# A change to a kernel

A Trainium2 kernel in raw Bass. Each change is traced through the code before it is run; then its result is given, and at the end why.

## The inputs

From the reference program:

~~~python
D_MODEL = 2048
BATCH = 1
SEQ = 256
DEPTH = 2
CHUNK = 64
N_EVEN = (DEPTH + 1) // 2
N_ODD = DEPTH // 2
A_HEADS = 8
A_DK = 128
A_DV = 128
A_WIDTH = A_HEADS * A_DV
B_GROUPS = 8
B_GROUP_DIM = 128
B_WIDTH = B_GROUPS * B_GROUP_DIM
SGU_BLOCK = 128
AB_IN = 4 * A_WIDTH + 2 * B_WIDTH
AB_MIX = A_WIDTH + B_WIDTH
C_HEADS = 32
C_KV_HEADS = 4
C_GROUP = C_HEADS // C_KV_HEADS
HEAD_DIM = 64
WINDOW = 128
WINDOW_CHUNKS = WINDOW // CHUNK
KW = WINDOW_CHUNKS * CHUNK
QKV_DIM = (C_HEADS + 2 * C_KV_HEADS) * HEAD_DIM
ATTN_SCALE = HEAD_DIM ** -0.5
NUM_BUCKETS = 32
MAX_DISTANCE = 128
D_FF = -(-8 * D_MODEL // (3 * 256)) * 256
EPS = 1e-6
kernel_name = "hybrid_hgrn2_sgu_swa_sink_trunk"
_drawn_inputs = setup_inputs
def setup_inputs(seed: int = 0) -> dict:
    key = jax.random.key(seed)
    ks = jax.random.split(key, 17)
    f32 = jnp.float32
    nrm = lambda k, shape, s: jax.random.normal(k, shape, f32) * s
    return {
        "x": nrm(ks[0], (BATCH, SEQ, D_MODEL), 1.0),
        "mix_norm": 1.0 + nrm(ks[1], (DEPTH, D_MODEL), 0.02),
        "ffn_norm": 1.0 + nrm(ks[2], (DEPTH, D_MODEL), 0.02),
        "final_norm": 1.0 + nrm(ks[3], (D_MODEL,), 0.02),
        "w_ab_in": nrm(ks[4], (N_EVEN, D_MODEL, AB_IN), D_MODEL ** -0.5),
        "a_lb_raw": nrm(ks[5], (N_EVEN, A_HEADS * A_DK), 1.0),
        "a_out_norm": 1.0 + nrm(ks[6], (N_EVEN, A_WIDTH), 0.02),
        "b_v_norm": 1.0 + nrm(ks[7], (N_EVEN, B_WIDTH), 0.02),
        "b_spatial_w": nrm(ks[8], (N_EVEN, B_GROUPS, SGU_BLOCK, SGU_BLOCK), SGU_BLOCK ** -0.5),
        "b_spatial_b": 1.0 + nrm(ks[9], (N_EVEN, B_GROUPS, SGU_BLOCK), 0.1),
        "w_ab_out": nrm(ks[10], (N_EVEN, AB_MIX, D_MODEL), AB_MIX ** -0.5),
        "w_qkv": nrm(ks[11], (N_ODD, D_MODEL, QKV_DIM), D_MODEL ** -0.5),
        "c_sinks": nrm(ks[12], (N_ODD, C_HEADS), 0.5),
        "w_c_out": nrm(ks[13], (N_ODD, C_HEADS * HEAD_DIM, D_MODEL), (C_HEADS * HEAD_DIM) ** -0.5),
        "rel_bias": nrm(ks[14], (NUM_BUCKETS, C_HEADS), 0.5),
        "w_ffn_in": nrm(ks[15], (DEPTH, D_MODEL, 2 * D_FF), D_MODEL ** -0.5),
        "w_ffn_out": nrm(ks[16], (DEPTH, D_FF, D_MODEL), D_FF ** -0.5),
    }
def setup_inputs(seed=0):
    import zlib
    import numpy as np
    out = dict(_drawn_inputs(seed))
    spreads = {}
    factors = {'mix_norm': 2.891,
     'ffn_norm': 8.621,
     'final_norm': 25.416,
     'a_out_norm': 18.354,
     'b_v_norm': 22.985,
     'c_sinks': 179.03,
     'b_spatial_b': 3.789,
     'rel_bias': 8.0}
    for name, (base, spread) in spreads.items():
        noise = np.random.default_rng([zlib.crc32(name.encode()), seed]).standard_normal(out[name].shape)
        drawn = base * np.exp(spread * noise) if base else spread * noise
        out[name] = __import__('jax').numpy.asarray(drawn.astype(out[name].dtype))
    for name, factor in factors.items():
        out[name] = (out[name] * factor).astype(out[name].dtype)
    return out
~~~

## The kernel

This version passes the check below. Parts that the changes do not touch are left out, as marked.

~~~python
import itertools
from contextlib import ExitStack
import concourse.bass as bass
import numpy as np
from concourse import mybir
F32 = mybir.dt.float32
F32R = mybir.dt.float32r
I32 = mybir.dt.int32
ALU = mybir.AluOpType
ACT = mybir.ActivationFunctionType
AX = mybir.AxisListType
P = 128
D = 2048
T = 256
NT = T // P
# ... lines 16 to 19 left out
CHUNK = 64
D_FF = 5632
FB = D_FF // W
X_PIECES = list(range(0, KT + 1, 2))
ABO_PAIRS = [0, 1, 2, 3]
CO_PAIRS = [1, 0, 2, 3]
# ... lines 26 to 32 stand in the diff
C_HEADS = 32
HD = 64
EPS = 1e-6
LOWEST = -3.0e38
LINE = 2048
RING = 8
# ... lines 39 to 56 left out
HI_OF = [3, 1, 2, 0]
# ... lines 58 to 60 left out
LAST_STRASSEN = max(g for g, (kind, _) in enumerate(GROUPS_UP) if kind == "strassen")
HI_DONE = list(itertools.accumulate([2 if kind == "strassen" else 1 for kind, _ in GROUPS_UP] + [1] * GROUPS))
PAIRS = sum(kind == "strassen" for kind, _ in GROUPS_UP)
STRASSEN_BEFORE = [sum(kind == "strassen" for kind, _ in GROUPS_UP[:g]) for g in range(N_UP)]
C_IDENT, C_CAUSAL, C_MASK = 0, 1, 2
N_CONST = 2 + len(LEVELS)
def shape_constants():
    s = np.arange(P)[:, None]
    t = np.arange(P)[None, :]
    mats = [s == t, (s <= t) & (s // CHUNK == t // CHUNK)]
    mats += [(s // (2 * b) == t // (2 * b)) & (s // b % 2 == 0) & (t // b % 2 == 1) for b in LEVELS]
    rel = np.arange(3 * CHUNK - 1) - (2 * CHUNK - 1)
# ... lines 73 to 77 left out
def trunk(nc, x_in, final_norm, w_ab_in, a_lb_raw, b_v_norm, w_ab_out, w_qkv, c_sinks, w_c_out,
          rel_bias, w_ffn_in, w_ffn_out, cols_in, spatial_in, consts_in, onehot_in, x_t_in, out):
    ctx = ExitStack()
    with ctx:
        place = [-(-nc.sbuf_base // LINE) * LINE]
        def sb(name, shape, dt=F32, at=None):
            size = -(-4 * int(np.prod(shape[1:])) // 32) * 32
            if at is None:
                at = place[0]
                place[0] += size
            return nc.alloc_sbuf_tensor_at(name, shape, dt, offset=at)
        def sem(name):
            return ctx.enter_context(nc.semaphore(name))
# ... lines 91 to 97 left out
        xT_hi = sb("xT_hi", [P, KT, T], F32R)
        xT_lo = sb("xT_lo", [P, KT, T], F32R)
        KB = 1024
# ... lines 101 to 120 left out
        sink = sb("sink", [P, C_KV, 2, 2])
# ... lines 122 to 130 left out
        bias = sb("bias", [P, C_KV, 2, 2, P], at=bias_at)
        bvn = sb("bvn", [P, 1024], at=bias_at)
        at_mix = scratch
        E = sb("E", [P, NT, 1024], at=at_mix)
        G = sb("G", [P, NT, 1024], at=at_mix + 8 * KB)
        kT = sb("kT", [P, NT, 1024], at=at_mix + 16 * KB)
        qT = sb("qT", [P, NT, 1024], at=at_mix + 24 * KB)
        x_t = sb("x_t", [P, KT + KT * T], at=at_mix)
        warm = sb("warm", [P, W], F32R, at=at_mix + 18 * KB)
        mixT_hi = sb("mixT_hi", [P, KT, T], F32R, at=at_mix)
        mixT_lo = sb("mixT_lo", [P, KT, T], F32R, at=at_mix + 16 * KB)
        r1 = at_mix + 32 * KB
        lf = sb("lf", [P, NT, 1024], at=r1)
        kk = sb("kk", [P, NT, 1024], at=r1 + 8 * KB)
        att = sb("att", [P, 3, 1024], at=r1)
        swT = sb("swT", [P, HEADS, P], at=bias_at + 4 * KB)
        v_a = sb("v_a", [P, NT, 1024], at=r1 + 12 * KB)
        f_raw = sb("f_raw", [P, NT, 1024], at=r1 + 16 * KB)
        q_tok = sb("q_tok", [P, NT, 1024], at=r1 + 20 * KB)
        v_b = sb("v_b", [P, NT, 1024], at=r1 + 20 * KB)
        mixB_hi = sb("mixB_hi", [P, HEADS, T], F32R, at=bias_at)
        mixB_lo = sb("mixB_lo", [P, HEADS, T], F32R, at=r1 + 20 * KB)
        o_sq = sb("o_sq", [P, NT, 1024], at=at_mix + 8 * KB)
        u_b = sb("u_b", [P, NT, 1024], at=r1 + 28 * KB)
        gate = sb("gate", [P, NT, 1024], at=r1 + 36 * KB)
        end = r1 + 44 * KB
# ... lines 157 to 170 left out
        x_sum = sb("x_sum", [P, PAIRS, 2, T], at=bias_at + 22 * KB)
# ... lines 172 to 176 left out
        hT = [(sb("h0T_hi", [P, 4, T], F32R, at=bias_at + 60 * KB), sb("h0T_lo", [P, 4, T], F32R, at=bias_at + 64 * KB)),
              (sb("h1T_hi", [P, 4, T], F32R, at=bias_at + 72 * KB), sb("h1T_lo", [P, 4, T], F32R, at=bias_at + 22 * KB))]
        fnorm = sb("fnorm", [P, D], at=bias_at + 40 * KB)
        k_even = sb("k_even", [P, 1024], at=at_mix + 4 * KB)
        k_odd = sb("k_odd", [P, 1024], at=r1 + 16 * KB)
        q_odd = sb("q_odd", [P, 1024], at=r1 + 16 * KB)
        kq_blk = [sb(f"kq{i}_blk", [P, 4, HEADS, 32], at=r1 + (28 + 4 * i) * KB) for i in range(2)]
# ... lines 184 to 201 stand in the diff
        ps = ctx.enter_context(nc.psum_tensor("ps", [P, 8, W], F32))
        PAIR = [ps[:, 2 * i:2 * i + 2, :] for i in range(4)]
        SIDE = [PAIR[2], PAIR[3]]
        flat = [pair.rearrange("p b n -> p (b n)") for pair in PAIR]
        side = flat[2:]
        ident = consts[:, C_IDENT, :]
# ... lines 208 to 247 left out
        pair_landed = [sem(f"pair{i}_landed") for i in range(6)]
        sum_step, group_hi_ready, group_lo_ready, group_used = (
            sem(n) for n in ("sum_step", "group_hi_ready", "group_lo_ready", "group_used"))
        p1_copied, out_step = sem("p1_copied"), sem("out_step")
        s_step, s_hi_ready, s_ready = sem("s_step"), sem("s_hi_ready"), sem("s_ready")
        y_copied, y_landed = sem("y_copied"), [sem("y0_landed"), sem("y1_landed")]
# ... lines 254 to 259 stand in the diff
        exp_ready, sinke_ready, den_step, probs_ready = (
            sem("exp_ready"), sem("sinke_ready"), sem("den_step"), sem("probs_ready"))
        pT_ready, ch_ready, cT_ready = sem("pT_ready"), sem("ch_ready"), sem("cT_ready")
        fnorm_in, weighted, last_tile, y_dve, y_act, stored, early_ms_ready = (
            sem(n) for n in ("fnorm_in", "weighted", "last_tile", "y_dve", "y_act", "stored", "early_ms_ready"))
# ... lines 265 to 270 left out
        def _(sp):
            def tiles(w):
                return lambda k0, col: w[col // W, k0 // 2]
            ab_w, abo_w, qkv_w, co_w = tiles(w_ab_in[0]), tiles(w_ab_out[0]), tiles(w_qkv[0]), tiles(w_c_out[0])
            def load(r, s, view, k0, col):
                if not (isinstance(r, int) and r == 0 and s < RAWS):
                    sp.wait_ge(lo_ready, r * RING + (s + 1 - RAWS))
                sp.dma_start(raw[:, s % RAWS, :].rearrange("p (k n) -> p k n", k=2),
                             view(k0, col)).then_inc(landed[s % RAWS], 16)
# ... lines 280 to 282 left out
            def load_output(base, view, order):
                for c, (n, k0) in enumerate(order):
                    load(base + c // RING, c % RING, view, k0, n * W)
# ... lines 286 to 288 left out
            def load_x_t(i):
                c = slice(KT + X_PIECES[i] * T if i else 0, KT + X_PIECES[i + 1] * T)
# ... lines 291 to 313 left out
            def load_ffn(layer, base):
                w1 = lambda k0, col: w_ffn_in[layer, 0, k0 // 2, :, :, col // D_FF, :]
# ... lines 316 to 319 left out
                def load_group(f, g, first):
                    dst = raw_of(g, first)
                    parts = []
                    for half in range(2):
                        if g < N_UP:
                            parts.append((dst[:, 2 * half:2 * half + 2, :], w_ffn_in[layer, f, GROUPS_UP[g][1], :, half]))
                        else:
                            n = g - N_UP
                            parts.append((dst[:, 2 * half:2 * half + 2, :], w2(4 * (f - 1) + 2 * half, n * W)))
# ... lines 329 to 336 left out
                    for part, src in parts:
                        sp.dma_start(part, src).then_inc(pair_landed[g % 6], 16)
# ... lines 339 to 351 left out
            def load_bias(first, last):
                sp.wait_ge(rel_out, 16)
                sp.wait_ge(group_used, group_at(0, FB - 1) + BLOCK_GROUPS)
                for j in range(first, last):
                    for h2 in range(2):
                        for pp in range(2):
                            head = 8 * j + 2 * pp + h2
                            src = bass.AP(tensor=rel_dram.tensor,
                                          offset=rel_dram.offset + head * CHUNK * 192 + CHUNK - 1,
                                          ap=[[191, CHUNK], [4 * CHUNK * 192, 2], [1, P]])
                            sp.dma_start(bias[pp * CHUNK:(pp + 1) * CHUNK, j, h2, :, :], src).then_inc(bias_in, 16)
# ... lines 363 to 367 left out
            load_output(R_CO, co_w, CO_ORDER)
# ... lines 369 to 376 left out
        def _(pool):
            pool.memset(ones[:, :], 1.0).then_inc(ones_set, 1)
            pool.wait_ge(ones_set, 1)
            pool.memset(swT[CHUNK:P, :, 0:CHUNK], 0.0).then_inc(swT_zeroed, 1)
# ... lines 381 to 383 left out
            def carry_in(f, layer):
# ... lines 385 to 387 left out
                for j in range(4):
                    src = bass.AP(tensor=hid_dram.tensor, offset=hid_dram.offset + j * 256,
                                  ap=[[1024, 32], [32 * 1024, 4], [1, 256]])
                    pool.dma_start(hid_rows[32 * j:32 * (j + 1), :, :, :, :].rearrange("p i k t b -> p i (k t b)"),
                                   src).then_inc(hid_in, 16)
# ... lines 393 to 396 left out
            def carry_x(layer, n):
# ... lines 398 to 403 left out
                for j in range(4):
                    src = bass.AP(tensor=x_dram[i].tensor, offset=x_dram[i].offset + j * 256,
                                  ap=[[1024, 32], [32 * 1024, 4], [1, 256]])
                    pool.dma_start(x_rows[i][32 * j:32 * (j + 1), :, :, :, :].rearrange("p i k t b -> p i (k t b)"),
                                   src).then_inc(x_rows_in[i], 16)
# ... lines 409 to 412 left out
            def carry_in_kq(m):
# ... lines 414 to 417 left out
                for j in range(4):
                    src = bass.AP(tensor=kq_dram[i].tensor, offset=kq_dram[i].offset + j * 256,
                                  ap=[[1024, 32], [32 * 1024, 4], [1, 256]])
                    pool.dma_start(kq_rows[i][32 * j:32 * (j + 1), :, :, :].rearrange("p i h b -> p i (h b)"),
                                   src).then_inc(kq_rows_in[i], 16)
# ... lines 423 to 440 left out
            def carry_q(j):
                pool.wait_ge(q_turned, j + 1)
                pool.dma_start(q_dram, q_blk[:, :, :, :, :].rearrange("p j k t b -> p j (k t b)")).then_inc(q_out, 16)
                pool.wait_ge(q_out, 16 * (j + 1))
                if j:
                    pool.wait_ge(qTc_ready, j)
                for i in range(4):
                    src = bass.AP(tensor=q_dram.tensor, offset=q_dram.offset + i * 256,
# ... lines 449 to 458 stand in the diff
                carry_in(0, layer)
                for f in range(1, FB):
                    add_y(f - 1, layer, 0)
                    if f < FB - 1:
                        carry_out(f, layer)
# ... lines 464 to 469 left out
        def _(act):
# ... lines 471 to 479 left out
            def ahead(r, s):
                for c in range(done[0], r * RING + s + 1):
                    hi(c // RING, c % RING)
                    done[0] = c + 1
            def xT_his(phase, g, banks):
                for b in range(2):
                    act.wait_ge(xt_done, xt_count(phase, g) + b + 1)
                    for h in range(2):
                        k = 4 * g + 2 * b + h
                        ins = act.mul(xT_hi[:, k, :], banks[:, b, h * T:(h + 1) * T],
# ... lines 490 to 518 left out
            def x_t_his(s):
                piece = [i for i in range(len(X_PIECES) - 1) if X_PIECES[i] <= 2 * s][-1]
                act.wait_ge(x_t_in_s[piece], 16)
                for k in range(2 * s, 2 * s + 2):
                    ins = act.mul(xT_hi[:, k, :], x_t[:, KT + k * T:KT + (k + 1) * T], x_t[:, k:k + 1])
                ins.then_inc(xh_ready, 1)
            def first_hi(k):
                return act.mul(xT_hi[:, k, :], x_t[:, KT + k * T:KT + (k + 1) * T], x_t[:, k:k + 1])
            def half(s, h):
                c = slice(h * W, (h + 1) * W)
# ... lines 529 to 532 left out
            half(0, 0).then_inc(half_hi, 1)
            first_hi(1).then_inc(xh_ready, 1)
            act.wait_ge(landed[0], 16)
            half(0, 1).then_inc(hi_ready, 1)
            x_t_his(1)
            act.wait_ge(landed[1], 16)
            half(1, 0).then_inc(half_hi, 1)
            half(1, 1).then_inc(hi_ready, 1)
# ... lines 541 to 567 left out
            for r in range(1, AB_ROUNDS):
# ... lines 569 to 579 left out
                if r == 2:
                    act.wait_ge(relv_ready, 1)
                    act.dma_start(rel_dram[:, :, 0:191],
                                  relv[:, 0:191].rearrange("h (o r) -> h o r", o=1).broadcast_to([C_HEADS, CHUNK, 191])
# ... lines 584 to 609 left out
                if r == 7:
                    act.dma_start(swT[0:CHUNK, :, :], spatial_in[0:CHUNK]).then_inc(sw_in, 16)
                    act.dma_start(swT[CHUNK:P, :, CHUNK:P], spatial_in[CHUNK:P, :, CHUNK:P]).then_inc(sw_in, 16)
# ... lines 613 to 677 left out
            def silu(f, layer, base):
# ... lines 679 to 683 left out
                for t in range(NT):
                    src = PAIR[0][:, t, :] if isinstance(f, int) and f == 0 else gu[:, t, :]
                    act.activation(hid[:, t, :], src, ACT.Silu,
# ... lines 687 to 691 left out
            def hT_his(f, layer, hT_hi):
                for b in range(2):
                    act.wait_ge(ht_done, 2 * layer + b + 1)
                    for h in range(2):
                        ins = act.copy(hT_hi[:, 2 * b + h, :], PAIR[2][:, b, h * T:(h + 1) * T])
# ... lines 697 to 702 left out
            def hi_group(f, layer, g, first, base, between=None):
                free_group(f, layer, g, first, base)
                src, dst = raw_of(g, first), group_hi[HI_OF[g % 4]]
                if g < N_UP and GROUPS_UP[g][0] == "strassen":
                    n = 3 * (STRASSEN_BEFORE[g] - PAIRS)
                    act.wait_ge(sum_step, f * (3 * PAIRS) + (layer * BLOCKS * 3 * PAIRS + n + 1))
                    act.copy(dst[:, 0:4, :].rearrange("p s w -> p (s w)"),
                             src[:, :, :].rearrange("p s w -> p (s w)")).then_inc(group_hi_ready, 1)
# ... lines 711 to 715 left out
                else:
                    act.wait_ge(pair_landed[g % 6], f * 64 + (32 * (group_at(layer, 0) // 6 + g // 6 + 1)))
                    act.copy(dst[:, 0:4, :].rearrange("p s w -> p (s w)"),
                             src[:, :, :].rearrange("p s w -> p (s w)")).then_inc(group_hi_ready, 1)
# ... lines 720 to 788 left out
            def read_kv():
                act.wait_ge(chunk_used, RING * (R_QKV + 1))
                for t in range(NT):
                    keys = PAIR[0][:, t, 0:C_KV * HD].rearrange("p (j d) -> p j d", j=C_KV)
                    for half in range(2):
                        act.mul(k_c[:, t, :, half, :], keys, rstd[:, 2, t:t + 1])
                    ins = act.mul(v_c[:, t, :], PAIR[0][:, t, C_KV * HD:W], rstd[:, 2, t:t + 1])
                ins.then_inc(qkv_read, 1)
# ... lines 797 to 802 stand in the diff
                    ins = act.mul(q_c[:, j % 2, t, :], PAIR[(j + 1) % 2][:, t, :], rstd[:, 2, t:t + 1])
                ins.then_inc(qkv_read, 1)
            def exps(j):
                for half in range(2):
                    act.wait_ge(top_ready, 2 * j + half + 1)
                    for n in range(2 * half, 2 * half + 2):
                        for hp in range(4):
                            k0 = CHUNK if n == 0 else 0
                            act.activation(probs[:, n, hp, k0:], probs[:, n, hp, k0:], ACT.Exp,
                                           bias=neg_top[:, n, hp:hp + 1], accum_out=denom[:, n, hp:hp + 1])
                    m = slice(2 * half, 2 * half + 2)
                    act.activation(sink_exp[:, m, :], sink_exp[:, m, :], ACT.Exp).then_inc(exp_ready, 1)
            def read_pT(j):
                act.wait_ge(c_done, c_item(j, "pT"))
                act.copy(pT[:, 2:4, :, :].rearrange("p n h q -> p (n h q)"), side[1]).then_inc(pT_ready, 1)
            def cT_his(j):
                for b in range(2):
                    act.wait_ge(c_done, c_item(j, "o"))
                    act.copy(mixT_hi[:, 4 * j:4 * j + 4, b * P:(b + 1) * P].rearrange("p k (n q) -> p n k q", n=2),
                             SIDE[0][:, b, :].rearrange("p (n k q) -> p n k q", n=2, k=4)).then_inc(ch_ready, 1)
# ... lines 823 to 829 left out
            def read_qT(j):
                act.wait_ge(c_done, c_item(j, "qT"))
                act.copy(qT_c[:, j % 2, :, :, :].rearrange("p n k q -> p k n q"),
                         side[1].rearrange("p (k n q) -> p k n q", k=4, n=4)).then_inc(qTc_ready, 1)
            ahead(Q + 1, 5)
            act.wait_ge(rstd_ready, 3)
            read_kv()
            for j in range(C_KV):
                r = Q + 2 + j
# ... lines 839 to 856 stand in the diff
            read_pT(3)
            ahead(R_CO + 2, 1)
            cT_his(3)
            output_rounds(R_CO, 3, CO_PAIRS)
            ffn(1, R_F1)
# ... lines 862 to 878 left out
            def scale_tile(t, g):
                c = slice(g * W, (g + 1) * W)
# ... lines 881 to 893 left out
        def _(dve):
# ... lines 895 to 901 left out
            def ahead(r, s):
                for c in range(done[0], r * RING + s + 1):
                    lo(c // RING, c % RING)
                    done[0] = c + 1
            def xT_los(phase, g, banks):
                for b in range(2):
                    dve.wait_ge(xh_ready, 8 * phase + 2 * g + b + 1)
                    for h in range(2):
                        k = 4 * g + 2 * b + h
                        ins = dve.scalar_tensor_tensor(
                            out=xT_lo[:, k, :], in0=banks[:, b, h * T:(h + 1) * T],
# ... lines 913 to 923 left out
            def x_rows_los(layer, n):
                phase, i = 2 * layer + 1, n % 2
                for b in range(2):
                    dve.wait_ge(xh_ready, 8 * phase + 2 * n + b + 1)
                    for h in range(2):
                        kk_ = 2 * b + h
                        k = 4 * n + kk_
                        for t in range(NT):
                            ts = slice(t * P, (t + 1) * P)
# ... lines 933 to 938 left out
            def norm(phase):
                dve.wait_ge(squares, 2 * GROUPS * (phase + 1))
                dve.tensor_reduce(rms[:, phase, :], ssq[:, phase, :, :], AX.X, ALU.add).then_inc(f_chain, 1)
# ... lines 942 to 953 left out
            def x_t_los(s):
                dve.wait_ge(xh_ready, s + 1)
                for k in range(2 * s, 2 * s + 2):
                    ins = dve.scalar_tensor_tensor(out=xT_lo[:, k, :], in0=x_t[:, KT + k * T:KT + (k + 1) * T],
# ... lines 958 to 960 left out
            def first_lo(k):
                return dve.scalar_tensor_tensor(out=xT_lo[:, k, :], in0=x_t[:, KT + k * T:KT + (k + 1) * T],
                                                scalar=x_t[:, k:k + 1], in1=xT_hi[:, k, :], op0=ALU.mult, op1=ALU.subtract)
            def half(s, h):
                c = slice(h * W, (h + 1) * W)
# ... lines 966 to 969 left out
            half(0, 0).then_inc(half_lo, 1)
# ... lines 971 to 973 left out
            half(0, 1).then_inc(lo_ready, 1)
            x_t_los(1)
            dve.wait_ge(half_hi, 2)
            half(1, 0).then_inc(half_lo, 1)
            dve.wait_ge(hi_ready, 2)
            half(1, 1).then_inc(lo_ready, 1)
# ... lines 980 to 989 left out
            def diffs(item, t, b):
# ... lines 991 to 997 left out
                if b < CHUNK:
# ... lines 999 to 1009 left out
            def turn_kq(m, src):
# ... lines 1011 to 1013 left out
                dve.transpose(kq_blk[i][:, :, :, :].rearrange("p j h b -> p h j b"), src[:, i, :]).then_inc(kq_turned, 1)
# ... lines 1015 to 1138 left out
            dve.tensor_tensor(e1[:, :, 1, :], g1[:, :, 1, :],
                              g1[:, :, 0, CHUNK - 1:CHUNK].broadcast_to([P, HEADS, CHUNK]), ALU.add).then_inc(e_ready, 1)
# ... lines 1141 to 1143 left out
            dve.tensor_tensor(E[:, 1, :], E[:, 1, :], qT[:, 1, :], ALU.mult).then_inc(scaled, 1)
# ... lines 1145 to 1261 left out
            def lo_group(f, layer, g, first=False):
                src, hi_part, lo_part = raw_of(g, first), group_hi[HI_OF[g % 4]], lo_of(g, first)
# ... lines 1264 to 1346 left out
            def add_last(n, r):
# ... lines 1348 to 1350 left out
                add_group(n, SIDE[n % 2])
# ... lines 1352 to 1367 left out
            for pp in range(2):
                src = sink_rows[pp * CHUNK:(pp + 1) * CHUNK, :].rearrange("p (j a b h) -> p j h a b", j=C_KV, a=2, b=2)
                for j in range(C_KV):
                    ins = dve.tensor_copy(sink[pp * CHUNK:(pp + 1) * CHUNK, j, :, :], src[:, j, :, :, pp])
            ins.then_inc(sink_ready, 1)
            def logits(j):
                if j == 0:
                    dve.wait_ge(bias_in, 16 * 16)
                dve.wait_ge(c_done, c_item(j, "logits"))
                for n in range(4):
                    k0 = CHUNK if n == 0 else 0
                    for h2 in range(2):
                        ins = dve.scalar_tensor_tensor(
                            out=probs[:, n, 2 * h2:2 * h2 + 2, k0:],
                            in0=SIDE[n // 2][:, h2, n % 2 * T:(n % 2 + 1) * T].rearrange("p (b k) -> p b k", b=2)[:, :, k0:],
                            scalar=HD ** -0.5, in1=bias[:, j, h2, :, k0:], op0=ALU.mult, op1=ALU.add)
                    if n % 2 == 1:
                        ins.then_inc(logit_ready, 1)
                for half in range(2):
                    m = slice(2 * half, 2 * half + 2)
                    dve.wait_ge(logit_ready, 2 * j + half + 1)
                    if half == 0:
                        dve.tensor_reduce(top[:, 0, :], probs[:, 0, :, CHUNK:], AX.X, ALU.max)
                        after(dve.tensor_reduce(top[:, 1, :], probs[:, 1, :, :], AX.X, ALU.max))
                    else:
                        after(dve.tensor_reduce(top[:, m, :], probs[:, m, :, :], AX.X, ALU.max))
# ... lines 1394 to 1397 left out
            def normalize(j, half):
                m = slice(2 * half, 2 * half + 2)
                dve.wait_ge(exp_ready, 2 * j + half + 1)
                after(dve.tensor_tensor(denom[:, m, :], denom[:, m, :], sink_exp[:, m, :], ALU.add))
                after(dve.reciprocal(top[:, m, :], denom[:, m, :]))
                for n in range(2 * half, 2 * half + 2):
                    k0 = CHUNK if n == 0 else 0
                    inv = top[:, n, :].rearrange("p (h o) -> p h o", o=1).broadcast_to([P, 4, P - k0])
                    ins = dve.tensor_tensor(probs[:, n, :, k0:], probs[:, n, :, k0:], inv, ALU.mult)
                ins.then_inc(probs_ready, 1)
            def read_pT(j):
                dve.wait_ge(c_done, c_item(j, "pT"))
                dve.tensor_copy(pT[0:CHUNK, 0, :, :].rearrange("p h q -> p (h q)"), ps[0:CHUNK, 4, :])
                dve.tensor_copy(pT[:, 1, :, :].rearrange("p h q -> p (h q)"), ps[:, 5, :]).then_inc(pT_ready, 1)
            def cT_los(j):
                for b in range(2):
                    dve.wait_ge(ch_ready, 2 * j + b + 1)
                    m = lambda a: a[:, 4 * j:4 * j + 4, b * P:(b + 1) * P].rearrange("p k (n q) -> p n k q", n=2)
                    for n in range(2):
                        ins = dve.tensor_tensor(m(mixT_lo)[:, n], SIDE[0][:, b, n * T:(n + 1) * T].rearrange("p (k q) -> p k q", k=4),
                                                m(mixT_hi)[:, n], ALU.subtract)
                    ins.then_inc(cT_ready, 1)
# ... lines 1420 to 1425 stand in the diff
                    dve.wait_ge(q_out, 16 * j)
                for t in range(NT):
                    ins = dve.transpose(q_blk[:, :, :, t, :].rearrange("p j k b -> p k j b"), q_c[:, j % 2, t, :])
                ins.then_inc(q_turned, 1)
            for j in range(C_KV):
                r = Q + 2 + j
                ahead(r, 5)
                if j < C_KV - 1:
# ... lines 1434 to 1447 stand in the diff
            normalize(3, 0)
            normalize(3, 1)
            ahead(R_CO + 1, 6)
            read_pT(3)
            ahead(R_CO + 2, 1)
            cT_los(3)
            output_rounds(R_CO, 3, CO_PAIRS, CO_ORDER)
# ... lines 1455 to 1459 left out
            def weigh(g, t):
                c = slice(g * W, (g + 1) * W)
# ... lines 1462 to 1469 left out
            def add_tile(g, t):
                c = slice(g * W, (g + 1) * W)
                dve.wait_ge(last_tile, 2 * t + g - 1)
                dve.tensor_tensor(x[:, t, c], x[:, t, c], SIDE[g % 2][:, t, :], ALU.add).then_inc(x_added, 1)
            def early_mean(t):
                after(dve.tensor_reduce(early_ms[:, t, :], ssq[:, 4, t:t + 1, 0:3], AX.X, ALU.add))
# ... lines 1476 to 1479 left out
            def scale_last(t):
                c = slice((GROUPS - 1) * W, D)
# ... lines 1482 to 1484 left out
            def scale_group_2(t):
                c = slice(2 * W, 3 * W)
# ... lines 1487 to 1505 left out
        def _(pe):
            def chunk(r, s, a_hi, a_lo, banks, k0, first, last):
# ... lines 1508 to 1510 left out
                for h in range(2):
# ... lines 1512 to 1515 left out
                    for t in range(NT):
                        ts = slice(t * P, (t + 1) * P)
                        for i, (a, w) in enumerate(((a_hi, w_hi), (a_hi, w_lo), (a_lo, w_hi))):
                            ins = pe.matmul(banks[:, t, :], a[:, k0 + h, ts], w[:, s, h * W:(h + 1) * W],
                                            start=first and h == 0 and i == 0, stop=last and h == 1 and i == 2)
                ins.then_inc(chunk_used, 1)
            def chunks(r, first, last, a_hi, a_lo, banks):
                for s in range(first, last):
                    chunk(r, s, a_hi, a_lo, banks, 2 * s, s == 0, s == RING - 1)
            def fresh_round(r, base, between):
                for s in range(RING):
                    if base + s:
                        pe.wait_ge(xT_ready, base + s + 1)
                    chunks(r, s, s + 1, xT_hi, xT_lo, PAIR[0])
                    if s in between:
                        between[s]()
            def turn_x(phase, g, banks, added):
                if added:
                    pe.wait_ge(x_added, added)
                for b in range(2):
                    for h in range(2):
                        for t in range(NT):
                            c = (4 * g + 2 * b + h) * P
                            ins = pe.transpose(banks[:, b, h * T + t * P:h * T + (t + 1) * P], x[:, t, c:c + P], ident)
# ... lines 1540 to 1549 left out
            chunks(1, 0, 8, xT_hi, xT_lo, PAIR[1])
# ... lines 1551 to 1554 left out
            X = (xT_hi, xT_lo)
            pe.wait_ge(ab_read, 1)
            chunks(2, 0, 8, *X, PAIR[0])
            pe.wait_ge(relv_ready, 1)
            pe.wait_ge(const_in, 16)
            for t in range(NT):
                pe.wait_ge(lf_ready, t + 1)
                dst = side_item(t)
                for h in range(HEADS):
                    c = slice(h * P, (h + 1) * P)
# ... lines 1565 to 1567 left out
            chunks(3, 0, 8, *X, PAIR[1])
            pe.wait_ge(ab_read, 3)
            chunks(4, 0, 8, *X, PAIR[0])
            pe.wait_ge(ab_read, 4)
            chunks(5, 0, 8, *X, PAIR[1])
            for r in range(6, 11):
                pe.wait_ge(ab_read, r - 1)
                chunks(r, 0, 8, *X, PAIR[r % 2])
                for t in range(NT):
                    pe.wait_ge(side_free[t], r - 5)
                    pe.wait_ge(scaled, 2 * (r - 6) + t + 1)
                    for h in range(HEADS):
                        c = slice(h * P, (h + 1) * P)
# ... lines 1581 to 1583 left out
            chunks(11, 0, 2, *X, PAIR[1])
# ... lines 1585 to 1587 left out
            for t in range(NT):
                dst = side_item(12 + t)
                for g in range(HEADS):
                    c = slice(g * P, (g + 1) * P)
                    ins = pe.matmul(dst[:, c], swT[:, g, :], v_b[:, t, c], start=True, stop=True)
                ins.then_inc(item_done, 1)
            chunks(11, 2, 6, *X, PAIR[1])
# ... lines 1595 to 1613 left out
            def output_chunks(base, order, pairs, first, last):
                for c in range(first, last):
                    n, k0 = order[c]
# ... lines 1617 to 1627 left out
            for h in range(HEADS):
                c = slice(h * P, (h + 1) * P)
# ... lines 1630 to 1632 left out
            for h in range(HEADS):
                c = slice(h * P, (h + 1) * P)
# ... lines 1635 to 1638 left out
            for h in range(HEADS):
                c = slice(h * P, (h + 1) * P)
# ... lines 1641 to 1654 left out
            def turn_hidden(f, layer):
                pe.wait_ge(hid_ready, f * 2 + (2 * FB * layer + 2))
                for b in range(2):
                    for h in range(2):
                        for t in range(NT):
                            c = (2 * b + h) * P
                            ins = pe.transpose(PAIR[2][:, b, h * T + t * P:h * T + (t + 1) * P], hid[:, t, c:c + P], ident)
                    ins.then_inc(ht_done, 1)
            def down(r, f, layer, first, last, hT_hi, hT_lo):
                for s in range(first, last):
# ... lines 1665 to 1669 left out
                    chunk(r, s, hT_hi, hT_lo, SIDE[n % 2], s % 2 * 2, s % 2 == 0, s % 2 == 1)
# ... lines 1671 to 1675 left out
            def plain_group(g, first, last):
                hi_part, lo_part = group_hi[HI_OF[g % 4]], group_lo[g % 6]
                for q in range(4):
                    k = 2 * GROUPS_UP[g][1] + q // 2
                    for t in range(NT):
                        ts = slice(t * P, (t + 1) * P)
# ... lines 1682 to 1685 left out
            def strassen_group(g, first, last, shared_free, first_block):
                hi_part, lo_part, sums_lo = group_hi[HI_OF[g % 4]], lo_of(g, first_block), sum_lo[HI_OF[g % 4]]
                p = GROUPS_UP[g][1]
                t0, t1 = slice(0, P), slice(P, T)
# ... lines 1690 to 1700 left out
            def down_group(g):
                hi_part, lo_part = group_hi[HI_OF[g % 4]], group_lo[g % 6]
                n = g - N_UP
                for k in range(4):
                    for t in range(NT):
                        ts = slice(t * P, (t + 1) * P)
# ... lines 1707 to 1709 left out
            def ffn(layer, base, between):
# ... lines 1711 to 1713 left out
                chunks(base + 1, 0, 8, *X, PAIR[1])
# ... lines 1715 to 1758 left out
            chunks(Q + 1, 0, 3, *X, PAIR[1])
            pe.wait_ge(qkv_read, 1)
            for j in range(C_KV):
                for t in range(NT):
                    ins = pe.transpose(side[0][:, j * T + t * P:j * T + (t + 1) * P],
                                       k_c[:, t, j, :, :].rearrange("p a d -> p (a d)"), ident)
            ins.then_inc(c_done, 1)
            chunks(Q + 1, 3, 8, *X, PAIR[1])
            def turn_q(j):
                pe.wait_ge(qkv_read, j + 2)
                pe.wait_ge(logit_ready, 2 * j)
                for k in range(4):
                    for t in range(NT):
                        ins = pe.transpose(side[1][:, k * T + t * P:k * T + (t + 1) * P],
                                           q_c[:, j % 2, t, k * P:(k + 1) * P], ident)
                ins.then_inc(c_done, 1)
            def query_key(j):
# ... lines 1776 to 1783 stand in the diff
                    for half in range(2):
                        for h2 in range(2):
                            p = slice(h2 * HD, (h2 + 1) * HD)
                            c = (n % 2 * 2 + half) * P
                            ins = pe.matmul(SIDE[n // 2][:, h2, c + k0:c + P],
                                            qT_c[p, j % 2, n, 2 * half:2 * half + 2, :].rearrange("p k q -> p (k q)"),
                                            kT_c[p, j, w0:w0 + P - k0], start=True, stop=True)
                ins.then_inc(c_done, 1)
            def turn_probs(j):
                for n in range(4):
                    if n % 2 == 0:
                        pe.wait_ge(probs_ready, 2 * j + n // 2 + 1)
                    if n == 2 and j == C_KV - 2:
                        pe.wait_ge(qTc_ready, j + 2)
                    for hp in range(4):
# ... lines 1799 to 1808 stand in the diff
                    for h2 in range(2):
                        ins = pe.matmul(SIDE[0][h2 * HD:(h2 + 1) * HD, n // 2, n % 2 * T:(n % 2 + 1) * T],
                                        v_c[0:keys, tile_, j * HD:(j + 1) * HD],
                                        pT[0:keys, n, 2 * h2:2 * h2 + 2, :].rearrange("p a q -> p (a q)"),
                                        start=True, stop=True)
                ins.then_inc(c_done, 1)
            for j in range(C_KV - 1):
# ... lines 1816 to 1837 stand in the diff
            query_key(3)
            co(6, 8)
            pe.wait_ge(cT_ready, 6)
            co(8, 10)
            turn_probs(3)
            co(10, 11)
            probs_values(3)
            co(11, 12)
            pe.wait_ge(cT_ready, 8)
# ... lines 1847 to 1851 left out
            for t in range(NT):
                for n in range(2, GROUPS):
# ... lines 1854 to 1856 left out
                    for k in range(4):
                        ts = slice(t * P, (t + 1) * P)
                        for i, (a, w) in enumerate(((hT[1][0], w_hi), (hT[1][0], w_lo), (hT[1][1], w_hi))):
                            ins = pe.matmul(SIDE[n % 2][:, t, :], a[:, k, ts], w[:, 2 * n + k // 2, k % 2 * W:(k % 2 + 1) * W],
# ... lines 1861 to 1867 left out
    return layer if n % 2 else 2 * layer + n // 2
def xt_count(phase, g):
    return (0, 0, 2, 10)[phase] + (2 * g if phase % 2 == 0 else 0)
def group_at(layer, f):
    return (layer * BLOCKS + f - 1) * BLOCK_GROUPS
# ... lines 1873 to 1886 stand in the diff
def weight_tiles(w):
    depth, rows, n = w.shape
    return w.reshape(depth, rows // (2 * P), 2, P, n // W, W).transpose(0, 4, 1, 3, 2, 5)
def gate_up_tiles(w):
    depth, rows, _ = w.shape
    return w.reshape(depth, rows // (2 * P), 2, P, 2, FB, W).transpose(0, 5, 1, 3, 2, 4, 6)
VECTORS = ["mix_norm", "ffn_norm", "a_out_norm", "b_spatial_b"]
def kernel(**inputs):
# ... lines 1895 to 1903 left out
    arrays["cols_in"] = np.ascontiguousarray(vectors.T)
    arrays["spatial_in"] = np.ascontiguousarray(np.asarray(inputs["b_spatial_w"])[0].transpose(2, 0, 1))
    arrays["consts"], arrays["onehot"] = consts, onehot
    x_t = np.asarray(inputs["x"])[0].T.reshape(KT, P, T).transpose(1, 0, 2).reshape(P, KT * T)
    gamma = np.asarray(inputs["mix_norm"]).reshape(-1, P)[COLS[0]:COLS[0] + KT].T
    arrays["x_t"] = np.ascontiguousarray(np.concatenate([gamma, x_t], axis=1))
    args = [nc.dram_tensor(n, a.shape, F32, kind="ExternalInput").ap() for n, a in arrays.items()]
    out = nc.dram_tensor("out", (1, T, D), F32, kind="ExternalOutput").ap()
# ... lines 1912 to 1914 left out
~~~

## The check

Each version is built for the chip and then run in the instruction-level simulator with its race detector on. The run must end, and the outputs must be finite and agree with the reference within bounds. A version can fail by a data race, a semaphore race, a deadlock, NaN or inf, wrong values, a read of memory that it has not written, or a refusal by the build. The simulator fills memory that was never written with NaN and refuses most reads of bytes that still belong to an earlier tile. The race detector takes semaphore waits and drains, with what follows from them, as order. Queue order serves between TensorE's matmuls and transposes, except in the row-tile case below; on another engine it does not order a compute instruction's write after an earlier compute instruction's read, whatever the distance. It also counts as data races, when nothing orders them, two engines on one PSUM bank and 32-partition quadrant, reads included; two matmuls from different row tiles of one tiling mode into one bank and quadrant; and two Pool instructions in which different Q7 cores both read or both write the same 16 partitions, the cores being counted from each operand's start partition. A wait on an engine's compute instruction covers its earlier compute instructions. Most reads of SBUF or PSUM bytes last written under another tensor's name are refused, padding included.

## Change 1, to the kernel above

~~~diff
--- before.py
+++ after.py
@@ -26,7 +26,7 @@
 LATER = [(n, k) for n in (2, 3) for k in range(0, 16, 2)]
 ABO_ORDER = [(0, 8), (0, 10), (0, 12), (0, 14), (1, 8), (1, 10), (1, 12), (1, 14),
              (0, 0), (0, 2), (0, 4), (0, 6), (1, 0), (1, 2), (1, 4), (1, 6)] + LATER
-CO_ORDER = [(0, 0), (0, 2), (0, 4), (0, 6), (1, 0), (1, 2), (1, 4), (1, 6),
+CO_ORDER = [(0, 0), (0, 2), (1, 0), (1, 2), (0, 4), (0, 6), (1, 4), (1, 6),
             (0, 8), (0, 10), (1, 8), (1, 10), (0, 12), (0, 14), (1, 12), (1, 14)] + LATER
 COLS = [0, 32, 16, 48]
 C_KV = 4
@@ -184,18 +184,21 @@
         kq_rows = [sb(f"kq{i}_rows", [P, 4, HEADS, 32], at=r1 + (36 + 4 * i) * KB) for i in range(2)]
         x_blk = [sb(f"x{i}_blk", [P, 4, 4, NT, 32], at=r1 + (28 + 4 * i) * KB) for i in range(2)]
         x_rows = [sb(f"x{i}_rows", [P, 4, 4, NT, 32], at=r1 + (36 + 4 * i) * KB) for i in range(2)]
+        p_blk = [sb("p0_blk", [P, 4, 8, 32], at=at_mix + 8 * KB), sb("p1_blk", [P, 4, 8, 32], at=at_mix + 24 * KB)]
+        p_rows = [sb(f"p{i}_rows", [P, 4, 8, 32], at=r1 + (36 + 4 * i) * KB) for i in range(2)]
         q_blk = sb("q_blk", [P, 4, 4, NT, 32], at=at_mix + 12 * KB)
         q_rows = sb("q_rows", [P, 4, 4, NT, 32], at=at_mix + 28 * KB)
         q_c = sb("q_c", [P, 2, NT, W], at=r1)
         qT_c = sb("qT_c", [P, 2, 4, 4, CHUNK], at=r1 + 8 * KB)
         k_c = sb("k_c", [P, NT, C_KV, 2, HD], at=r1 + 16 * KB)
         kT_c = sb("kT_c", [P, C_KV, T], at=r1 + 20 * KB)
-        v_c = sb("v_c", [P, 3, C_KV * HD], at=r1 + 24 * KB)
+        v_c = sb("v_c", [P, 4, C_KV * HD], at=r1 + 24 * KB)
         probs = sb("probs", [P, 4, 4, P], at=r1 + 28 * KB)
         pT = sb("pT", [P, 4, 4, P], at=r1 + 36 * KB)
         assert end == scratch + 76 * KB and small_end <= nc.sbuf_usable_end, (end, small_end, nc.sbuf_usable_end)
         rel_dram = nc.dram_tensor("rel_dram", [C_HEADS, CHUNK, 192], F32, kind="Internal").ap()
         hid_dram = nc.dram_tensor("hid_dram", [P, 4, 8 * 32], F32, kind="Internal").ap()
+        p_dram = [nc.dram_tensor(f"p{i}_dram", [P, 4, 8 * 32], F32, kind="Internal").ap() for i in range(2)]
         q_dram = nc.dram_tensor("q_dram", [P, 4, 8 * 32], F32, kind="Internal").ap()
         x_dram = [nc.dram_tensor(f"x{i}_dram", [P, 4, 8 * 32], F32, kind="Internal").ap() for i in range(2)]
         kq_dram = [nc.dram_tensor(f"kq{i}_dram", [P, 4, 8 * 32], F32, kind="Internal").ap() for i in range(2)]
@@ -254,6 +257,7 @@
         qkv_read = sem("qkv_read")
         v_mid_in, sink_ready = sem("v_mid_in"), sem("sink_ready")
         c_done = sem("c_done")
+        p_turned, p_out, p_rows_in = sem("p_turned"), [sem("p0_out"), sem("p1_out")], [sem("p0_rows_in"), sem("p1_rows_in")]
         q_turned, q_out, q_rows_in = sem("q_turned"), sem("q_out"), sem("q_rows_in")
         kT_ready, qTc_ready = sem("kT_ready"), sem("qTc_ready")
         logit_ready, top_step, top_ready = sem("logit_ready"), sem("top_step"), sem("top_ready")
@@ -449,10 +453,29 @@
                                   ap=[[1024, 32], [32 * 1024, 4], [1, 256]])
                     pool.dma_start(q_rows[32 * i:32 * (i + 1), :, :, :, :].rearrange("p i k t b -> p i (k t b)"),
                                    src).then_inc(q_rows_in, 16)
+            def carry_p(j):
+                for half in range(2):
+                    pool.wait_ge(p_turned, 2 * j + half + 1)
+                    for js, hs in (((slice(0, 2), slice(4, 8)), (slice(2, 4), slice(0, 8))) if half == 0 else ((slice(0, 4), slice(0, 8)),)):
+                        pool.dma_start(p_dram[half][:, js, hs.start * 32:hs.stop * 32],
+                                       p_blk[half][:, js, hs, :].rearrange("p j h b -> p j (h b)")).then_inc(p_out[half], 16)
+                for half in range(2):
+                    pool.wait_ge(p_out[half], (2 - half) * 16 * (j + 1))
+                    if j:
+                        pool.wait_ge(c_done, c_item(j - 1, "o"))
+                    for i in range(4):
+                        h0 = 4 if half == 0 and i < 2 else 0
+                        src = bass.AP(tensor=p_dram[half].tensor, offset=p_dram[half].offset + i * 256 + h0 * 32,
+                                      ap=[[1024, 32], [32 * 1024, 4], [1, (8 - h0) * 32]])
+                        pool.dma_start(p_rows[half][32 * i:32 * (i + 1), :, h0:, :].rearrange("p i h b -> p i (h b)"),
+                                       src).then_inc(p_rows_in[half], 16)
             for layer in range(2):
                 if layer:
-                    for j in range(C_KV - 1):
-                        carry_q(j)
+                    carry_q(0)
+                    carry_q(1)
+                    carry_p(0)
+                    carry_q(2)
+                    carry_p(1)
                 for n in range(3):
                     carry_x(layer, n)
                 carry_out(0, layer)
@@ -797,6 +820,7 @@
                 act.wait_ge(qkv_read, 1)
                 act.dma_start(v_c[0:64, 2, :], v_c[64:128, 0, :]).then_inc(v_mid_in, 16)
                 act.dma_start(v_c[64:128, 2, :], v_c[0:64, 1, :]).then_inc(v_mid_in, 16)
+                act.dma_start(v_c[64:128, 3, :], v_c[0:64, 0, :]).then_inc(v_mid_in, 16)
             def read_q(j):
                 act.wait_ge(chunk_used, RING * (R_QKV + j + 2))
                 for t in range(NT):
@@ -839,18 +863,24 @@
                 ahead(r, 5)
                 read_q(j)
                 ahead(r, 7)
+                if j == C_KV - 1:
+                    cT_his(1)
                 if j >= 1:
                     exps(j - 1)
                 if j == C_KV - 1:
                     read_qT(j)
-                if j >= 1:
-                    ahead(r + 1, 3 if j < C_KV - 1 else 2)
-                    read_pT(j - 1)
-                if j < C_KV - 1:
+                    ahead(r + 1, 2)
+                    read_pT(2)
+                    ahead(r + 1, 3)
+                    cT_his(2)
+                else:
+                    if j:
+                        ahead(r + 1, 3)
+                    if j == 2:
+                        cT_his(0)
                     read_rows(j)
-                if j >= 1:
-                    ahead(r + 1, 5 if j < C_KV - 1 else 3)
-                    cT_his(j - 1)
+                    if j:
+                        ahead(r + 1, 5)
             ahead(R_CO + 1, 5)
             exps(3)
             ahead(R_CO + 2, 0)
@@ -1420,6 +1450,15 @@
             ahead(Q + 2, 0)
             dve.wait_ge(c_done, c_item(0, "kT"))
             dve.tensor_copy(kT_c[:, :, :].rearrange("p j t -> p (j t)"), side[0]).then_inc(kT_ready, 1)
+            def turn_p_blocks(j, half):
+                dve.wait_ge(probs_ready, 2 * j + half + 1)
+                if j:
+                    dve.wait_ge(p_out[half], (2 - half) * 16 * j)
+                for n in range(2 * half, 2 * half + 2):
+                    k0 = CHUNK if n == 0 else 0
+                    m = n % 2 * 4
+                    ins = dve.transpose(p_blk[half][:, k0 // 32:4, m:m + 4, :].rearrange("p j h b -> p h j b"), probs[:, n, :, k0:])
+                ins.then_inc(p_turned, 1)
             def turn_q_blocks(j):
                 dve.wait_ge(qkv_read, j + 2)
                 if j:
@@ -1434,14 +1473,22 @@
                     turn_q_blocks(j)
                 if j >= 1:
                     logits(j - 1)
+                if j == C_KV - 1:
+                    cT_los(1)
                 ahead(r, 7)
                 if j >= 1:
-                    normalize(j - 1, 0)
-                    normalize(j - 1, 1)
+                    for half in range(2):
+                        normalize(j - 1, half)
+                        if j < C_KV - 1:
+                            turn_p_blocks(j - 1, half)
                     ahead(r + 1, 3 if j < C_KV - 1 else 1)
-                    read_pT(j - 1)
+                    if j == 2:
+                        cT_los(0)
+                    if j == C_KV - 1:
+                        read_pT(2)
                     ahead(r + 1, 5 if j < C_KV - 1 else 3)
-                    cT_los(j - 1)
+                    if j == C_KV - 1:
+                        cT_los(2)
             ahead(R_CO + 1, 4)
             logits(3)
             ahead(R_CO + 1, 5)
@@ -1776,8 +1823,11 @@
                 pe.wait_ge(kT_ready, 1)
                 pe.wait_ge(qTc_ready, j + 1)
                 if j >= 1:
-                    pe.wait_ge(cT_ready, 2 * j)
-                    pe.wait_ge(pT_ready, 2 * j)
+                    pe.wait_ge(logit_ready, 2 * j)
+                if j >= 2:
+                    pe.wait_ge(cT_ready, 2 if j == 2 else 6)
+                if j == C_KV - 1:
+                    pe.wait_ge(pT_ready, 2)
                 for n in range(4):
                     k0 = CHUNK if n == 0 else 0
                     w0 = CHUNK * (n - 1) + k0
@@ -1799,10 +1849,24 @@
                         k0 = CHUNK if n == 0 else 0
                         ins = pe.transpose(ps[0:P - k0, 4 + n, hp * P:(hp + 1) * P], probs[:, n, hp, k0:], ident)
                 ins.then_inc(c_done, 1)
+            def rows_values(j):
+                pe.wait_ge(logit_ready, 2 * j + 4)
+                pe.wait_ge(v_mid_in, 48)
+                for half in range(2):
+                    pe.wait_ge(p_rows_in[half], 64 * (j + 1))
+                for n in range(4):
+                    keys = slice(CHUNK if n == 0 else 0, P)
+                    tile_ = (3, 0, 2, 1)[n]
+                    for h2 in range(2):
+                        m = n % 2 * 4 + 2 * h2
+                        ins = pe.matmul(SIDE[0][h2 * HD:(h2 + 1) * HD, n // 2, n % 2 * T:(n % 2 + 1) * T].rearrange(
+                                            "p (a i b) -> p a i b", a=2, i=4),
+                                        v_c[keys, tile_, j * HD:(j + 1) * HD],
+                                        p_rows[n // 2][keys, :, m:m + 2, :].rearrange("p i a b -> p a i b"),
+                                        start=True, stop=True)
+                ins.then_inc(c_done, 1)
             def probs_values(j):
-                pe.wait_ge(pT_ready, 2 * j + 2)
-                if j == 0:
-                    pe.wait_ge(v_mid_in, 32)
+                pe.wait_ge(pT_ready, 2 * j - 2)
                 for n in range(4):
                     keys = CHUNK if n == 0 else P
                     tile_ = (0, 0, 2, 1)[n]
@@ -1816,22 +1880,21 @@
                 r = Q + 2 + j
                 pe.wait_ge(qkv_read, j + 1)
                 chunks(r, 0, 5, *X, PAIR[j % 2])
-                if j >= 1:
-                    turn_probs(j - 1)
-                chunks(r, 5, 7, *X, PAIR[j % 2])
-                if j >= 1:
-                    probs_values(j - 1)
-                chunks(r, 7, 8, *X, PAIR[j % 2])
+                if j == 2:
+                    rows_values(0)
+                chunks(r, 5, 8, *X, PAIR[j % 2])
                 query_key(j)
             pe.wait_ge(qkv_read, 4)
             def co(first, last):
                 output_chunks(R_CO, CO_ORDER, CO_PAIRS, first, last)
-            pe.wait_ge(cT_ready, 4)
+            pe.wait_ge(cT_ready, 2)
+            pe.wait_ge(qkv_read, 5)
             co(0, 2)
+            rows_values(1)
             turn_q(3)
             co(2, 4)
+            pe.wait_ge(cT_ready, 4)
             turn_probs(2)
-            pe.wait_ge(qkv_read, 5)
             co(4, 5)
             probs_values(2)
             co(5, 6)
@@ -1873,14 +1936,8 @@
 def c_item(j, step):
     if step == "kT":
         return 1
-    order = []
-    for i in range(C_KV):
-        if i == C_KV - 1:
-            order.append((i, "qT"))
-        if i:
-            order += [(i - 1, "pT"), (i - 1, "o")]
-        order.append((i, "logits"))
-    order += [(C_KV - 1, "pT"), (C_KV - 1, "o")]
+    order = [(0, "logits"), (1, "logits"), (0, "o"), (2, "logits"), (1, "o"), (3, "qT"), (2, "pT"), (2, "o"), (3, "logits"),
+             (3, "pT"), (3, "o")]
     return 2 + order.index((j, step))
 NAMES = ["x", "final_norm", "w_ab_in", "a_lb_raw", "b_v_norm", "w_ab_out", "w_qkv", "c_sinks",
          "w_c_out", "rel_bias", "w_ffn_in", "w_ffn_out"]
~~~

### Trace

1. The hunks in order.
 - `CO_ORDER`: interleaves columns 0 and 1 in pairs.
 - Buffers: `p_blk` at at_mix+8 KB and +24 KB, `p_rows` at r1+36 and +40 KB, `v_c` grows to 4 tiles, two `p_dram`.
 - Semaphores: `p_turned`, `p_out[2]`, `p_rows_in[2]`.
 - Pool: `carry_p`, called in the order q0, q1, p0, q2, p1.
 - ACT: third `v_mid_in` DMA; exps, pT and cT are resequenced.
 - DVE: `turn_p_blocks`, resequenced cT_los and read_pT.
 - PE: `query_key` waits, `rows_values`, the `probs_values` count, the main loop and the co sequence.
 - `c_item`: new order.

2. Space. `v_c` is 4*256*4 = 4096 bytes, r1+24 to r1+28 KB, ending where `probs` starts. Each `p_blk` is 4 KB: at_mix+8..12 lies in mixT_hi k 8..11, and +24..28 in mixT_lo k 8..11, both written only by cT(2). `q_blk` starts at +12. `p_rows` covers r1+36..44, the bytes of `pT`. No overlap beyond intended reuse.

3. Does the transposed layout feed the right values? DVE transposes 32x32 blocks, so p_blk[32a+r, j, h, b] = probs[32a+b, h, 32j+r]. For n=0, k0=64, and `k0 // 32:4` gives j=2,3, again key 32j+r. The DRAM offset is 1024*(32a+r)+256j+32h+b. The read with `i * 256` and [[1024,32],[32768,4],[1,256]] gives p_rows[32i+r, a, h, b] = probs[32a+b, h, 32i+r]: keys on partitions, as wanted. For half 0 and i<2, h0=4, so heads 0..3 (n=0, keys 0..63) are skipped, and they are also left out of the writing DMAs. `rows_values` reads n=0 only at keys 64..127. Nothing unwritten is read.

4. V tiles: n=0 uses tile 3, partitions 64..127, a copy of tokens 0..63; n=1 uses tile 0, n=2 tile 2, n=3 tile 1. `v_mid_in` 48 covers three DMAs. The values agree with the window, and the output view (a i b) matches the rhs order a, i, b.

5. Row tiles: the n=0 matmul now sits at rows 64..127, K=64, M=64. Earlier `query_key` matmuls into bank 4 use row tile 0 with M=128, and `logit_ready 2 * j + 4` shows them finished and read. Later ones wait for cT_ready. Both h2 halves of n=0 share the row tile, and n=1 is K=128, another mode. No clash.

6. `c_done` order on PE: kT 1, logits0 2, logits1 3, o0 4, logits2 5, o1 6, qT3 7, pT2 8, o2 9, logits3 10, pT3 11, o3 12. The new list gives the same numbers. `pT_ready` counts 2 for j=2 and 4 for j=3, matching `2 * j - 2`.

7. PSUM reuse. query_key(1) waits logit_ready 2. rows_values(0) waits logit_ready 4, then writes SIDE[0]. query_key(2) waits cT_ready 2. rows_values(1) waits logit_ready 6. turn_q(3) takes side[1] after logit_ready 6. turn_probs(2) waits cT_ready 4, and qTc_ready 4 before n=2. query_key(3) waits cT_ready 6 and pT_ready 2. `co` for column 1 uses PAIR[0], last held by q3, and qkv_read 5 precedes it. co(0,4) uses k 0..7 only as (0,0),(0,2),(1,0),(1,2), thus k 0..3, covered by cT_ready 2. co(4..8) uses k 4..7 after cT_ready 4. The start flags of `output_chunks` are in left-out lines.

8. Deadlock? Pool p0 needs p_turned 2, from DVE trip j=1 after exps(0). ACT at j=2 runs exps(1), cT_his(0), read_rows(2). PE runs rows_values(0) before query_key(2), needing logits(1) and p_rows_in 64, neither of which needs read_rows(2). carry_p(1) waits c_done 4, already produced by then. At j=3 ACT's cT_his(1) needs rows_values(1), which needs logits(2) and p1; DVE runs logits(2) before cT_los(1). No cycle appears.

9. SBUF reuse by the new carry. `p_blk[half]` is rewritten for j=1 after p_out[0] 32 or p_out[1] 16, so the store DMAs have read it. `p_rows` is rewritten after c_done 4, so rows_values(0) has read it. `pT` is written after c_done 8, past rows_values(1).

10. DRAM reuse: what holds the j=1 write of `p_dram` behind the j=0 reads of it? In carry_p(0) the second loop issues four DMAs per half, p_dram to p_rows, signalling `p_rows_in[half]`. carry_p(1) opens with `pool.wait_ge(p_turned, 2 * j + half + 1)`, value 3, then immediately issues `pool.dma_start(p_dram[0][...])`. Its c_done wait stands only in the later loop.
 - p_turned 3 comes from DVE turn_p_blocks(1, 0). That waits probs_ready 3 and p_out[0] 32; p_out counts the stores, not the reads.
 - probs_ready 3 follows exp_ready 3, from exps(1), from top_ready 3, from logits(1), from c_done 3, which is query_key(1). PE issues that before rows_values(0).
 - The only printed wait on `p_rows_in` is in rows_values. Its result, c_done 4, reaches ACT in cT_his(0), after exps(1), and DVE in cT_los(0), after both turn_p_blocks(1, *).

11. Could carry_q(2), between the two, close it? It waits q_turned 3, q_out 48 and qTc_ready 2. q_turned 3 needs qkv_read 4, from read_q(2), which waits chunk_used through round Q+3, before rows_values(0). qTc_ready 2 is read_rows(1), fed by q_rows_in. Chunk preparation before exps(1) stops at (Q+4, 7), whose slots are freed by round Q+3. None passes through p_rows_in.

12. Contrast q_dram: its next store waits q_turned, which needs read_q(j+1) on ACT, issued behind read_rows(j), whose input is the q_rows transfer; that chain is absent for p. Both DMAs go out on the Pool queue, but the Trainium skill's DMA page says nothing orders DMAs across the 16 engines and only a completion semaphore does.

13. Weighing: values, counts, PSUM and progress hold in the printed lines. The write of p_dram[0] and p_dram[1] for j=1 has no ordering after the j=0 reads into p_rows, on every schedule, since no semaphore path exists. The forecast is a data race in DRAM reported by the detector.

Verdict before the run: it fails with a data race (chance of passing: 12 in 100).

### Result

The version passed the check.

## Why change 1 passed

A near version read memory that it had not written, or went out of bounds:

~~~text
RuntimeError: Attempt to read data for sbuf tensor p0_blk_159 (id: 116) accessed memory that's potentially conflicting with
  - g3_hi_106 (line 88, 
~~~

From that version to this one:

~~~diff
--- before.py
+++ after.py
@@ -457,13 +457,16 @@
                 for half in range(2):
                     pool.wait_ge(p_turned, 2 * j + half + 1)
-                    pool.dma_start(p_dram[half], p_blk[half][:, :, :, :].rearrange("p j h b -> p j (h b)")).then_inc(p_out[half], 16)
+                    for js, hs in (((slice(0, 2), slice(4, 8)), (slice(2, 4), slice(0, 8))) if half == 0 else ((slice(0, 4), slice(0, 8)),)):
+                        pool.dma_start(p_dram[half][:, js, hs.start * 32:hs.stop * 32],
+                                       p_blk[half][:, js, hs, :].rearrange("p j h b -> p j (h b)")).then_inc(p_out[half], 16)
                 for half in range(2):
-                    pool.wait_ge(p_out[half], 16 * (j + 1))
+                    pool.wait_ge(p_out[half], (2 - half) * 16 * (j + 1))
                     if j:
                         pool.wait_ge(c_done, c_item(j - 1, "o"))
                     for i in range(4):
-                        src = bass.AP(tensor=p_dram[half].tensor, offset=p_dram[half].offset + i * 256,
-                                      ap=[[1024, 32], [32 * 1024, 4], [1, 256]])
-                        pool.dma_start(p_rows[half][32 * i:32 * (i + 1), :, :, :].rearrange("p i h b -> p i (h b)"),
+                        h0 = 4 if half == 0 and i < 2 else 0
+                        src = bass.AP(tensor=p_dram[half].tensor, offset=p_dram[half].offset + i * 256 + h0 * 32,
+                                      ap=[[1024, 32], [32 * 1024, 4], [1, (8 - h0) * 32]])
+                        pool.dma_start(p_rows[half][32 * i:32 * (i + 1), :, h0:, :].rearrange("p i h b -> p i (h b)"),
                                        src).then_inc(p_rows_in[half], 16)
             for layer in range(2):
@@ -1451,5 +1454,5 @@
                 dve.wait_ge(probs_ready, 2 * j + half + 1)
                 if j:
-                    dve.wait_ge(p_out[half], 16 * j)
+                    dve.wait_ge(p_out[half], (2 - half) * 16 * j)
                 for n in range(2 * half, 2 * half + 2):
                     k0 = CHUNK if n == 0 else 0
~~~

The easiest place to break was the first window. `turn_p_blocks` writes `p_blk[half][:, k0 // 32:4, m:m + 4, :]`, and for n=0, k0=64 it leaves j 0..1, heads 0..3 of `p_blk[0]` unwritten. The near version stored `p_blk[half][:, :, :, :]`, and its message names `p0_blk_159` over bytes of `g3_hi_106`, likely that corner. Here the store is split into `(slice(0, 2), slice(4, 8)), (slice(2, 4), slice(0, 8))`. The load starts at `h0 = 4` for i<2, and `rows_values` reads n=0 only at keys 64..127. Two stores per j give 32, matching `(2 - half) * 16 * (j + 1)`.

The reuse of `p_dram` also holds. Pool issues the eight `p_rows` loads of j=0, then the store of `carry_q(2)`, and stands at `pool.wait_ge(q_out, 16 * (j + 1))`, 48, before `carry_p(1)`. By the Trainium skill's DMA page, on SWDGE all 16 engines post the +1, and each is a strongly ordered write landing after that engine's earlier writes. So 48 implies that the earlier loads have landed. That the simulator's detector uses this same path is likely; its pass shows only that it saw an order.

On a chip. No chip run of this version is shown, and a pass in the simulator leaves that open.

The trace in hindsight. Step 10 asked the right question and step 11 closed it wrongly. Step 11 met `q_out 48` in `carry_q(2)` but traced only `q_turned` and `qTc_ready`, then concluded "None passes through p_rows_in". It assumed that only a wait on `p_rows_in` itself could show the loads done. Step 12 quoted the page's sentence that nothing orders DMAs across the 16 engines, and left out the completion rule of the same page: the increment is a strongly ordered write on each engine, and SWDGE uses all 16 for the increment. The order `carry_p(0)`, `carry_q(2)`, `carry_p(1)` on Pool, with the full-count wait on a later Pool DMA, was printed. Step 13's "no semaphore path exists" falls with it. Step 3 was right about the unwritten corner, and step 9 uses the count of 32 for `p_out[0]` correctly.

To carry over. When a DRAM bounce buffer is reused by DMAs from Pool, look for a full-count wait on any later SWDGE DMA before the rewrite, since it covers the earlier ones; and check that the store skips blocks that a masked transpose never wrote.
